# A change to a kernel

A Trainium2 kernel in raw Bass. Each change is traced through the code before it is run; then its result is given, and at the end why.

## The inputs

From the reference program:

~~~python
D_MODEL = 1024
BATCH = 1
SEQ = 512
DEPTH = 2
DEC_BATCH = 1
DEC_SEQ = 64
PAST_LEN = 128
CHUNK = 64
LEFT_CHUNKS = 8
BAND_PAST = LEFT_CHUNKS * CHUNK
BAND = BAND_PAST + CHUNK
N_HEADS = 16
HEAD_DIM = D_MODEL // N_HEADS
REL_CLIP = 128
N_REL = 2 * REL_CLIP + 1
CONV_WIDTH = 31
CONV_STATE = CONV_WIDTH - 1
N_GROUPS = 4
EXPERTS_PER_GROUP = 8
N_EXPERTS = N_GROUPS * EXPERTS_PER_GROUP
TOP_K_IN_GROUP = 2
D_EXPERT = D_MODEL // 4
N_MIXERS = 2
N_ATTN_LAYERS = (DEPTH + 1) // 2
N_CONV_LAYERS = DEPTH // 2
RMS_EPS = 1e-6
LN_EPS = 1e-5
KV_KEEP = min(BAND_PAST, PAST_LEN)
kernel_name = 'streaming_chunkattn_conformerconv_hmoe'
_drawn_inputs = setup_inputs
def setup_inputs(seed: int = 0) -> dict:
    key = jax.random.key(seed)
    ks = jax.random.split(key, 26)
    f32 = jnp.float32
    D = D_MODEL
    A, C, L = N_ATTN_LAYERS, N_CONV_LAYERS, DEPTH
    def nrm(k, shape, scale):
        return jax.random.normal(k, shape, f32) * scale
    return {
        'x_prompt': nrm(ks[0], (BATCH, SEQ, D), 1.0),
        'x_sample': nrm(ks[1], (DEC_BATCH, DEC_SEQ, D), 1.0),
        'cache_attn_k': nrm(ks[2], (A, DEC_BATCH, KV_KEEP, N_HEADS, HEAD_DIM), 1.0),
        'cache_attn_v': nrm(ks[3], (A, DEC_BATCH, KV_KEEP, N_HEADS, HEAD_DIM), 1.0),
        'cache_conv': nrm(ks[4], (C, DEC_BATCH, CONV_STATE, D), 0.5),
        'norm_mix': 1.0 + nrm(ks[5], (L, D), 0.05),
        'norm_ffn': 1.0 + nrm(ks[6], (L, D), 0.05),
        'norm_final': 1.0 + nrm(ks[7], (D,), 0.05),
        'w_qkv': nrm(ks[8], (A, D, 3 * D), D ** -0.5),
        'w_o': nrm(ks[9], (A, D, D), D ** -0.5),
        'rel_table': nrm(ks[10], (A, N_HEADS, N_REL), 0.5),
        'w_pw1': nrm(ks[11], (C, D, 2 * D), D ** -0.5),
        'b_pw1': nrm(ks[12], (C, 2 * D), 0.02),
        'w_dw': nrm(ks[13], (C, CONV_WIDTH, D), CONV_WIDTH ** -0.5),
        'b_dw': nrm(ks[14], (C, D), 0.02),
        'ln_g': 1.0 + nrm(ks[15], (C, D), 0.05),
        'ln_b': nrm(ks[16], (C, D), 0.02),
        'w_pw2': nrm(ks[17], (C, D, D), D ** -0.5),
        'b_pw2': nrm(ks[18], (C, D), 0.02),
        'w_group': nrm(ks[19], (L, D, N_GROUPS), D ** -0.5),
        'b_group': nrm(ks[20], (L, N_GROUPS), 0.01),
        'w_router': nrm(ks[21], (L, D, N_EXPERTS), D ** -0.5),
        'b_router': nrm(ks[22], (L, N_EXPERTS), 0.01),
        'w_gate': nrm(ks[23], (L, N_EXPERTS, D, D_EXPERT), D ** -0.5),
        'w_up': nrm(ks[24], (L, N_EXPERTS, D, D_EXPERT), D ** -0.5),
        'w_down': nrm(ks[25], (L, N_EXPERTS, D_EXPERT, D), D_EXPERT ** -0.5),
    }
def setup_inputs(seed=0):
    import zlib
    import numpy as np
    out = dict(_drawn_inputs(seed))
    spreads = {}
    factors = {'ln_b': 2.939}
    for name, (base, spread) in spreads.items():
        noise = np.random.default_rng([zlib.crc32(name.encode()), seed]).standard_normal(out[name].shape)
        drawn = base * np.exp(spread * noise) if base else spread * noise
        out[name] = __import__('jax').numpy.asarray(drawn.astype(out[name].dtype))
    for name, factor in factors.items():
        out[name] = (out[name] * factor).astype(out[name].dtype)
    return out
~~~

## The kernel

This version passes the check below. Parts that the changes do not touch are left out, as marked.

~~~python
from contextlib import ExitStack
import concourse.bass as bass
from concourse import mybir
F32 = mybir.dt.float32
I32 = mybir.dt.int32
ALU = mybir.AluOpType
ACT = mybir.ActivationFunctionType
AX = mybir.AxisListType
P = 128
ROWS64 = 64
BIG = 3.0e38
class Steps:
    def __init__(self, engine, sem):
        self.engine, self.sem, self.base, self.count = engine, sem, 0, 0
# ... lines 15 to 28 left out
def encoder(nc, x_prompt, x_sample, cache_attn_k, cache_attn_v, cache_conv,
# ... lines 30 to 33 left out
    SEQ, D = x_prompt.shape[1:]
    DEC = x_sample.shape[1]
    TOKENS = SEQ + DEC
    TILES = SEQ // P + 1
    rows = [P] * (TILES - 1) + [DEC]
    C = D // P
# ... lines 40 to 54 left out
    MAXQ = (TOKENS - 1) // CAP
    OVER = 2 * ((2 * TOKENS // CAP + 1) // 2)
    OPAIRS = OVER // 2
    RC = GROUPS + EXPERTS
    assert HD == CHUNK == DEC and HEADS * HD == D and KEEP == P and C == 8 and FC == 2
    SCALE = float(HD) ** -0.5
    KCOLS = SEQ + KEEP + DEC
    WIN = 2 * P
    EXT = P - 1 + WIN
    SPAN = STATE + SEQ + STATE + DEC
# ... lines 65 to 67 left out
    with ExitStack() as ctx:
# ... lines 69 to 72 left out
        psum = ctx.enter_context(nc.psum_tensor("bank", [P, 8, 512], F32))
        bank = [psum[:, i, :] for i in range(8)]
# ... lines 75 to 100 left out
        before = sb("before", [P, TILES, EXPERTS])
# ... lines 102 to 135 left out
        xt = xt_flat[:, 0:C * TOKENS].rearrange("p (c t) -> p c t", c=C)
        xf = xt_flat[:].rearrange("p (j d) -> p j d", j=TILES)
        xf_pc = xt_flat[:].rearrange("p (j q c) -> p j c q", j=TILES, c=C)
        xw = work[:, 0:C * TOKENS].rearrange("p (c t) -> p c t", c=C)
        junk = work[:, C * TOKENS:C * TOKENS + D]
# ... lines 141 to 149 left out
        part = cut(ring[:, 0, :], [W3, W3] + [TOKENS + DEC, KCOLS, (TILES + 1) * P] * 2 + [2 * SEQ])
# ... lines 151 to 160 left out
        part = cut(work[:], [PROBS * 2 * SEQ, 2 * 2 * P, 2 * P, EXT + 1])
# ... lines 162 to 165 left out
        ot = xn_flat[:, 0:C * TOKENS].rearrange("p (c t) -> p c t", c=C)
# ... lines 167 to 175 left out
        part = cut(work[:], [2 * C * P, 2 * C * P, SPAN, SPAN, TOKENS])
        wp = [part[s].rearrange("p (w c n) -> p w c n", w=2, c=C) for s in range(2)]
        u = part[2:4]
        sig = part[4]
        dw_flat = xn_flat[:, 0:C * TOKENS]
        dw = dw_flat.rearrange("p (c t) -> p c t", c=C)
# ... lines 182 to 184 left out
        SIDE = 11
        LAST_SIDE, LAST_PE = 7, 11
        LAST_DVE = LAST_SIDE + LAST_PE
# ... lines 188 to 193 left out
        side, prod = part[5:7], part[7:9]
        acc = [psum[:, b:b + 2, :].rearrange("p b k -> p (b k)")[:, 0:OUTS] for b in (4, 6)]
        GT = TOKENS // 2
# ... lines 197 to 201 left out
        tails = [a[:, C * TOKENS:C * TOKENS + 4 * P] for a in (xn_flat, xt_flat)] + [diag_flat[:]]
        diag = [tails[k // 4][:, k % 4 * P:(k % 4 + 1) * P] for k in range(LAST_PE)]
        sq = xt_flat[:, 0:C * TOKENS].rearrange("p (c t) -> p c t", c=C)
# ... lines 205 to 239 left out
        u_filled = sem("u_filled"); last_done = sem("last_done"); conv_done = sem("conv_done"); prod_done = sem("prod_done"); side_done = sem("side_done")
        last_mm = sem("last_mm"); last_ev = sem("last_ev")
        mean_mm = sem("mean_mm"); centred = sem("centred"); sq_done = sem("sq_done"); var_mm = sem("var_mm")
        var_ev = sem("var_ev"); std_done = sem("std_done"); scaled = sem("scaled"); swished = sem("swished")
# ... lines 244 to 253 left out
        def norm_dve(dve, steps, n, j):
# ... lines 255 to 261 left out
            nc.vector.scalar_tensor_tensor(out, x[0:r, j, :], ss[0:r, 2, j:j + 1], gain[0:r, 0, :], ALU.mult,
                                           ALU.mult).then_inc(normed, 1)
# ... lines 264 to 276 left out
        def turn_copy(eng, copy, n, j, half, done):
            r, at = rows[j], TILES * n + j
            if n == 1 and j == 0:
                for s in range(2):
                    eng.wait_ge(kv_out[s], 64 * PAIRS // 2 + 16)
            eng.wait_ge(turned, at + 1)
            src = bank[TURN_BANKS[at % 2][half]][:].rearrange("p (c t) -> p c t", c=4)
            dst = xw if n % 2 else xt
            copy(dst[:, 4 * half:4 * half + 4, j * P:j * P + r], src[:, :, 0:r]).then_inc(done, 1)
        def turn_act(act, n, j):
            turn_copy(act, nc.scalar.copy, n, j, 0, turn_ev_a)
# ... lines 288 to 308 left out
        def wait_x(eng, n, j):
            if n == 0:
                eng.wait_ge(x_in[j], 16)
            elif n % 2:
                eng.wait_ge(proj_ev, 2 * TILES * (n // 2) + 2 * (j + 1))
            else:
                eng.wait_ge(combined, TILES * (n // 2 - 1) + j + 1)
# ... lines 316 to 319 left out
        def project_pe(pe, l, act_t, w, ready):
# ... lines 321 to 333 left out
            def both_halves():
                pe.wait_ge(proj_ev, 2 * TILES * l + 2 * LAST - 1)
                for c in range(C):
                    for h in range(2):
                        mm = nc.tensor.matmul(bank[3][h * DEC:(h + 1) * DEC, :], act_t[:, c, SEQ:TOKENS],
# ... lines 339 to 355 left out
        def project_dve(dve, steps, l, bias_row):
            LAST = TILES - 1
            def add(j, h):
                dve.wait_ge(proj_mm, 2 * TILES * l + 2 * j + h + 1)
                r, cols = rows[j], slice(h * HALF, (h + 1) * HALF)
                src = bank[3][h * DEC:(h + 1) * DEC, :] if j == LAST else bank[3 + h][0:r, :]
# ... lines 362 to 389 left out
        def step(t):
            i = t - 1
            if i < 0:
                return None, DEC, KEEP + DEC, SEQ, SEQ
# ... lines 394 to 396 left out
        HT = TOKENS // 2
        def attn_pe(pe):
            def project(n, s, k, piece):
# ... lines 400 to 431 left out
                if piece == "v4":
                    pe.wait_ge(k_ev, 2 * n + 2)
                    for c in range(C // 2):
                        for e in range(2):
                            mm = nc.tensor.matmul(bank[1][e * DEC:(e + 1) * DEC, 0:P], xt_tile(2 * c + e, TILES - 1),
# ... lines 437 to 467 left out
            def values(n, s, k, t):
# ... lines 469 to 471 left out
                if t == 0:
# ... lines 473 to 475 left out
                    for j, m in ((TILES, KEEP), (TILES - 1, DEC)):
                        for h in range(2):
                            hd = slice(h * HD, (h + 1) * HD)
                            at = 0 if j == TILES else DEC
                            mm = nc.tensor.matmul(bank[2][hd, 0:DEC], vv[s][0:m, j, hd], pt[0:m, h, at:at + DEC],
# ... lines 481 to 492 left out
            def key_rows(n, s):
                pe.wait_ge(os_ev, n + 1)
                nc.tensor.transpose(bank[2][:, 0:P], kt[s][:, SEQ - KEEP:SEQ], ident[:, :])
                nc.tensor.transpose(bank[2][0:DEC, P:2 * P], kt[s][:, SEQ:TOKENS], ident[:, :]).then_inc(krow_mm, 1)
# ... lines 497 to 525 left out
            def first_value(j):
                pe.wait_ge(turn_ev_a, j + 1)
                pe.wait_ge(turn_ev_d, j + 1)
                if j == 0:
                    pe.wait_ge(wv_in, 16)
                    pe.sem_inc(wa_in[0], 16)
                last = j == TILES - 1
                if last:
                    for c in range(C // 2):
                        for e in range(2):
                            mm = nc.tensor.matmul(bank[4][e * DEC:(e + 1) * DEC, 0:P], xt_tile(2 * c + e, j),
# ... lines 537 to 560 left out
        def attn_act(act, steps):
# ... lines 562 to 564 left out
            def small_copy(n, s):
                act.wait_ge(small_mm, n + 1)
                nc.scalar.copy(kt[s][:, TOKENS:KCOLS], bank[2][:, P:2 * P]).then_inc(small_ev, 1)
            def key_row_copy(n, s, k):
                act.wait_ge(krow_mm, n + 1)
                act.wait_ge(kv_out[s], 64 * k + 16)
                nc.scalar.copy(k_rows[:, s, 0, :], bank[2][:, 0:P])
                nc.scalar.copy(k_rows[0:DEC, s, 1, :], bank[2][0:DEC, P:2 * P]).then_inc(krow_ev, 1)
# ... lines 573 to 580 left out
            def pt_copy(n, t):
                i, q, nk, q0, k0 = step(t)
                act.wait_ge(pt_mm, n * STEPS + t + PT_LEAD + 1)
                if i is None:
                    nc.scalar.copy(pt[:, :, 0:DEC], psum[:, 5:7, 0:DEC])
                    nc.scalar.copy(pt[0:DEC, :, DEC:2 * DEC], psum[0:DEC, 5:7, DEC:2 * DEC]).then_inc(pt_ev, 1)
                else:
                    nc.scalar.copy(pt[:, :, 0:nk], psum[:, 5:7, 0:nk]).then_inc(pt_ev, 1)
# ... lines 589 to 604 left out
            act.sem_inc(pt_ev, PT_LEAD)
            act.sem_inc(pt_mm, PT_LEAD)
            act.sem_inc(last_done, FREE)
            for m in (base, *extras):
                act.sem_inc(m.xt_ev_a, FREE)
                act.sem_inc(m.y_ev_a, FREE)
# ... lines 611 to 619 left out
        def attn_dve(dve, steps):
# ... lines 621 to 628 left out
            def value4_copy(n, s, k, b=1):
                dve.wait_ge(v4_mm, 2 * (n + 1))
                dve.wait_ge(kv_out[s], 64 * k + 16)
                rows4 = vv[s][0:DEC, TILES - 1, :]
                steps.done(V.tensor_copy(rows4, bank[b][DEC:2 * DEC, 0:P]))
                V.tensor_tensor(rows4, rows4, bank[b][0:DEC, 0:P], ALU.add).then_inc(v4_ev, 1)
            def add_bias(n, t):
# ... lines 636 to 642 left out
                if i is None:
                    V.tensor_tensor(prob[0:q, b, :, KEEP:nk], psum[0:q, 3:5, 0:DEC], here(KEEP, DEC), ALU.add)
                    V.tensor_tensor(prob[0:q, b, :, 0:KEEP], psum[0:q, 3:5, DEC:nk], here(0, KEEP),
# ... lines 646 to 656 left out
            def normalise(n, t):
# ... lines 658 to 661 left out
                for h in range(2):
                    ins = V.tensor_scalar(prob[0:q, b, h, 0:nk], prob[0:q, b, h, 0:nk], soft[0:q, b, 2, h:h + 1], None,
                                          ALU.mult)
                ins.then_inc(probs, 1)
            def sample_copy(n):
                dve.wait_ge(os_mm, n + 1)
                V.tensor_copy(xn_flat[:, dyn(n * TOKENS + SEQ, DEC)], bank[2][:, 0:DEC]).then_inc(os_ev, 1)
            def prompt_copy(n):
                dve.wait_ge(op_mm, n + 1)
                V.tensor_copy(xn_flat[:, dyn(n * TOKENS, SEQ)], bank[7][:]).then_inc(op_ev, 1)
# ... lines 672 to 687 left out
            dve.sem_inc(score_free, SC_LEAD)
            for begins_free in (op_ev, *(x for m in (base, *extras) for x in (m.xt_ev_d, m.y_ev_d, m.hid))):
                dve.sem_inc(begins_free, FREE)
# ... lines 691 to 740 left out
        def attn_pool(pool):
            def store(n, s):
# ... lines 743 to 747 left out
                for src, dst in ((k_rows[0:DEC, s, 1, :], ks_out[0, 0]), (vv[s][0:DEC, TILES - 1, :], vs_out[0, 0])):
                    pool.dma_start(heads2d(dst)[KEEP - DEC:KEEP, cols(n)], src).then_inc(kv_out[s], 16)
# ... lines 750 to 792 left out
        def choose_dve(dve, steps, l, j, part):
# ... lines 794 to 798 left out
            if part == 0:
# ... lines 800 to 802 left out
                do(V.scalar_tensor_tensor(some[:, 0:GROUPS], lg, t(0), few, ALU.is_equal, ALU.mult))
                do(V.tensor_reduce(t(1), some[:, 0:GROUPS], AX.X, ALU.max))
                do(V.tensor_scalar(pen[0:r, :], few, t(1), -BIG, ALU.not_equal, ALU.mult))
# ... lines 806 to 810 left out
            do(V.scalar_tensor_tensor(some, kept, t(2), down_iota[0:r, :], ALU.is_equal, ALU.mult))
            do(V.tensor_reduce(t(3), some, AX.X, ALU.max))
            do(V.tensor_scalar(hot[0:r, 0, j, :], down_iota[0:r, :], t(3), None, ALU.is_equal))
            do(V.scalar_tensor_tensor(second_of, hot[0:r, 0, j, :], -BIG, kept, ALU.mult, ALU.add))
            do(V.tensor_reduce(t(4), second_of, AX.X, ALU.max))
            do(V.scalar_tensor_tensor(some, second_of, t(4), down_iota[0:r, :], ALU.is_equal, ALU.mult))
# ... lines 817 to 826 left out
        def slots_dve(dve, steps, l, j):
# ... lines 828 to 832 left out
            dve.sem_inc(placed, 1)
            do(V.scalar_tensor_tensor(here, rank_sb[0:r, j, :], float(CAP), far_row[0:r, :], ALU.is_ge, ALU.mult))
            do(V.tensor_tensor(here, here, first_row[0:r, :], ALU.add))
            do(V.tensor_tensor(here, here, rank_sb[0:r, j, :], ALU.add))
            do(V.tensor_tensor(at_slot[0:r, :, j, :], hot[0:r, :, j, :], here.unsqueeze(1).to_broadcast([r, 2, EXPERTS]),
                               ALU.mult))
            do(V.tensor_reduce(slot_f[0:r, :, j], at_slot[0:r, :, j, :], AX.X, ALU.add))
            V.tensor_copy(near_slot[0:r, :, j], slot_f[0:r, :, j]).then_inc(routed, 1)
        def router_dve(dve, steps, l):
# ... lines 842 to 851 left out
            do(V.scalar_tensor_tensor(shift[:], ends[:, 0:EXPERTS], float(CAP), more_row[:], ALU.mult, ALU.add))
            do(V.tensor_tensor(place[:, 0, :, :], rank, over_tiles(first_row[:]), ALU.add))
            do(V.scalar_tensor_tensor(place[:, 1, :, :], rank, float(CAP), over_tiles(shift[:]), ALU.is_ge, ALU.mult))
            do(V.tensor_tensor(place[:, 0, :, :], place[:, 0, :, :], place[:, 1, :, :], ALU.add))
            do(V.tensor_tensor(at_slot[:], hot[:], place[:, 0, :, :].unsqueeze(1).to_broadcast([P, 2, TILES, EXPERTS]),
                               ALU.mult))
            do(V.tensor_reduce(slot_f[:], at_slot[:], AX.X, ALU.add))
            do(V.tensor_copy(slot[:], slot_f[:]))
            do(V.scalar_tensor_tensor(far_f[:], slot_f[:], float(EXPERTS * CAP), far_row[:, 0:2 * TILES].rearrange(
                "p (k j) -> p k j", k=2), ALU.is_lt, ALU.mult))
# ... lines 862 to 871 left out
            dve.sem_inc(further_known, 1)
            V.tensor_tensor(gexp[:], logits[:, :, 0:GROUPS], tok[:, 0, :].unsqueeze(2).to_broadcast([P, TILES, GROUPS]),
                            ALU.subtract).then_inc(gates_max, 1)
            V.tensor_tensor(tok[:, 6, :], tok[:, 4, :], tok[:, 2, :], ALU.subtract).then_inc(second, 1)
# ... lines 876 to 879 left out
            do(V.tensor_tensor(tok[:, 8, :], tok[:, 8, :], tok[:, 7, :], ALU.mult))
            do(V.reciprocal(gate_w[:, 0, :], tok[:, 8, :]))
            do(V.tensor_tensor(gate_w[:, 1, :], gate_w[:, 0, :], tok[:, 6, :], ALU.mult))
# ... lines 883 to 909 left out
        def combine_dve(dve, steps, l, j):
            r = rows[j]
            dve.wait_ge(gathered[j], 32 * (l + 1))
            steps.done(nc.vector.scalar_tensor_tensor(x[0:r, j, :], xn[0:r, j, :], gate_w[0:r, 0, j:j + 1],
                                                      x[0:r, j, :], ALU.mult, ALU.add))
            nc.vector.scalar_tensor_tensor(x[0:r, j, :], yg[0:r, j, :], gate_w[0:r, 1, j:j + 1],
                                           x[0:r, j, :], ALU.mult, ALU.add).then_inc(combined, 1)
# ... lines 917 to 949 left out
        def ex_turn_copy(eng, copy, m, i, s, half, done):
            eng.wait_ge(m.xt_mm, i + 1)
            copy(xte[s][:, 4 * half:4 * half + 4, :], bank[half][:].rearrange("p (c r) -> p c r", c=4)).then_inc(done, 1)
# ... lines 953 to 956 left out
        def ex_hid_dve(dve, m, i, s):
            dve.wait_ge(m.silu, i + 1)
            nc.vector.tensor_tensor(hid, sg, bank[2 + s][:, FE:2 * FE], ALU.mult).then_inc(m.hid, 1)
# ... lines 960 to 962 left out
        def ex_y_copy(eng, copy, m, i, s, k, half, done):
            eng.wait_ge(m.dn_mm, i + 1)
            if m is base:
                eng.wait_ge(m.y_out[s], 16 * k + 16)
            else:
                eng.wait_ge(m.y_free, i + FREE)
            copy(ysb[s][:, half * HALF:(half + 1) * HALF], bank[5 + half][:]).then_inc(done, 1)
        def rows_of(a, i):
            return a[dyn(i * P, P), :]
        def turns(eng, body, l):
            first = EPAIRS * l
            with eng.Fori(0, EPAIRS // 2 - 1) as it:
# ... lines 975 to 978 left out
        def extra_turns(eng, l, body):
            eng.wait_ge(further_known, l + 1)
            count = eng.value_load(over_count[0:1, 0:1], min_val=0, max_val=OPAIRS)
            with eng.If(count > 0):
                with eng.Fori(0, count) as it:
# ... lines 984 to 998 left out
        def experts_act(act, l):
            ex_turn_copy(act, nc.scalar.copy, base, EPAIRS * l, 0, 0, base.xt_ev_a)
            def body(i, s, k, local, more):
                ex_silu_act(act, base, i, s)
                if more:
                    ex_turn_copy(act, nc.scalar.copy, base, i + 1, (s + 1) % 2, 0, base.xt_ev_a)
                ex_y_copy(act, nc.scalar.copy, base, i, s, k, 0, base.y_ev_a)
            turns(act, body, l)
            extra = extras[l]
            def further(i):
                ex_turn_copy(act, nc.scalar.copy, extra, i, 0, 0, extra.xt_ev_a)
                ex_silu_act(act, extra, i, 0)
                ex_y_copy(act, nc.scalar.copy, extra, i, 0, i, 0, extra.y_ev_a)
# ... lines 1012 to 1049 left out
        def experts_sync(sp, l):
# ... lines 1051 to 1069 left out
            def extra_loads(o):
                sp.wait_ge(far_scattered, 16 * 2 * TILES * (l + 1))
                sp.dma_start(xe[0], rows_of(x_sorted, EPAIRS + o)).then_inc(extra.x_in[0], 16)
                with sp.If(tiles - 2 * o < 2):
                    sp.sem_inc(extra.gu_in[0], 32)
                    sp.sem_inc(extra.dn_in[0], 16)
# ... lines 1076 to 1085 left out
            def extra_store(o):
# ... lines 1087 to 1090 left out
                sp.sem_inc(extra.y_free, 1)
            sp.sem_inc(extra.y_free, FREE)
# ... lines 1093 to 1110 left out
            sp.sem_inc(extra_end, 1)
        def conv_load(sp, cc, s):
            wp1 = w_pw1[0].rearrange("(p c) n -> p c n", c=C)
            for w in range(2):
                sp.dma_start(wp[s][:, w, :, :], wp1[:, :, dyn(w * D + cc * P, P)]).then_inc(wp_in[s], 16)
        def conv_first(sp):
            sp.dma_start(raw[0:TAPS, :], w_dw[0]).then_inc(raw_in, 16)
            for n, row in enumerate((b_dw[0], ln_g[0], ln_b[0], b_pw1[0, 0:D], b_pw1[0, D:2 * D])):
                sp.dma_start(raw[TAPS + n:TAPS + n + 1, :], row.rearrange("(a n) -> a n", a=1)).then_inc(raw_in, 16)
            sp.dma_start(conv_cache, cache_conv[0, 0]).then_inc(cache_in, 16)
            sp.wait_ge(gathered[TILES - 2], 32)
            for s in range(2):
                conv_load(sp, s, s)
        def conv_sync(sp):
            sp.wait_ge(combined, TILES)
            sp.dma_start(w2, w_pw2[0].rearrange("(c p) n -> p c n", p=P)).then_inc(w2_in, 16)
            first_loads(sp, 1, 0)
            with sp.Fori(0, C // 2 - 1) as it:
                for s in range(2):
                    sp.wait_ge(glu_mm, 4 * it + 2 * s + 2)
                    conv_load(sp, 2 * it + s + 2, s)
        def conv_small_pe(pe):
            pe.wait_ge(raw_in, 16 * 6)
            for c in range(C):
                mm = nc.tensor.transpose(bank[5][:, c * NV:(c + 1) * NV], raw[0:NV, c * P:(c + 1) * P], ident[0:NV, 0:NV])
            mm.then_inc(raw_mm, 1)
            pe.wait_ge(cache_in, 16)
            for c in range(C):
                mm = nc.tensor.transpose(bank[6][:, c * STATE:(c + 1) * STATE], conv_cache[0:STATE, c * P:(c + 1) * P],
                                         ident[0:STATE, 0:STATE])
            mm.then_inc(raw_mm, 1)
        def conv_pe(pe):
            conv_small_pe(pe)
            pe.wait_ge(turn_ev_a, TILES * 3)
            pe.wait_ge(turn_ev_d, TILES * 3)
            def glu(n, s, k):
                for h in range(2):
                    if h == 0:
                        pe.wait_ge(wp_in[s], 32 * (k + 1))
                    pe.wait_ge(glu_done, 2 * n + h - 1 + GLU_LEAD)
                    for w in range(2):
                        for c in range(C):
                            mm = nc.tensor.matmul(bank[2 * h + w][:, 0:GT], wp[s][:, w, c, :], xt[:, c, h * GT:(h + 1) * GT],
                                                  start=c == 0, stop=c == C - 1)
                    mm.then_inc(glu_mm, 1)
            pe.wait_ge(raw_ev, 2)
            glu(0, 0, 0)
            with pe.Fori(0, C // 2 - 1) as it:
                for s in range(2):
                    glu(2 * it + s + 1, 1 - s, it + s)
            glu(C - 1, 1, C // 2 - 1)
            def mean(c):
                nc.tensor.matmul(bank[0][:], mean_w[:], dw[:, c, 0:SEQ], start=c == 0, stop=c == C - 1)
                return nc.tensor.matmul(bank[1][:, 0:DEC], mean_w[:], dw[:, c, SEQ:TOKENS], start=c == 0, stop=c == C - 1)
            def last_tap(k):
                t = LAST_SIDE + k
                nc.tensor.matmul(bank[2][:], diag[k], u[1][:, t:t + SEQ], start=k == 0, stop=k == LAST_PE - 1)
                return nc.tensor.matmul(bank[3][:, 0:DEC], diag[k], u[1][:, t + OUTS - DEC:t + OUTS],
                                        start=k == 0, stop=k == LAST_PE - 1)
            pe.wait_ge(glu_done, 2 * C - 1 + GLU_LEAD)
            for c in range(C - 2):
                pe.wait_ge(side_done, SIDE * (c + 1) + SIDE_LEAD)
                mean(c)
            pe.wait_ge(glu_done, 2 * C + GLU_LEAD)
            for k in range(LAST_PE):
                mm = last_tap(k)
            mm.then_inc(mean_mm, 1)
            pe.wait_ge(side_done, SIDE * (C - 1) + SIDE_LEAD)
            mean(C - 2)
            pe.wait_ge(conv_done, C + CONV_LEAD)
            mm = mean(C - 1)
            mm.then_inc(mean_mm, 1)
            pe.wait_ge(last_done, C + FREE)
            for c in range(C):
                mm = nc.tensor.transpose(bank[2 + c // 4][0:2 * STATE, (c % 4) * P:(c % 4 + 1) * P], last_u[:, c, :], ident[:])
            mm.then_inc(last_mm, 1)
            for c in range(C):
                pe.wait_ge(sq_done, c + 1)
                nc.tensor.matmul(bank[6][:], mean_w[:], sq[:, c, 0:SEQ], start=c == 0, stop=c == C - 1)
                mm = nc.tensor.matmul(bank[7][:, 0:DEC], mean_w[:], sq[:, c, SEQ:TOKENS], start=c == 0, stop=c == C - 1)
# ... lines 1191 to 1196 stand in the diff
            act.wait_ge(raw_mm, 2)
            nc.scalar.copy(state, bank[6][:, 0:C * STATE].rearrange("p (c k) -> p c k", c=C)).then_inc(raw_ev, 1)
            act.wait_ge(raw_ev, 2)
            def fill(n, s):
                act.wait_ge(conv_done, n - 1 + CONV_LEAD)
                nc.scalar.copy(cvec[s], chan_flat[:, dyn(n * NV, NV)])
                nc.scalar.copy(u[s][:, STATE + SEQ:2 * STATE + SEQ],
                               state_flat[:, dyn(n * STATE, STATE)]).then_inc(u_filled, 1)
                act.wait_ge(u_filled, n + 1)
            def gate(n, s, h):
                act.wait_ge(glu_mm, 2 * n + h + 1)
                act.wait_ge(glu_done, 2 * n + h - 1 + GLU_LEAD)
                nc.scalar.activation(sig[:, h * GT:(h + 1) * GT], bank[2 * h + 1][:, 0:GT], ACT.Sigmoid,
                                     bias=cvec[s][:, TAPS + 4:TAPS + 5]).then_inc(sig_done, 1)
            def last(n, s):
                act.wait_ge(glu_done, 2 * n + 2 + GLU_LEAD)
                nc.scalar.copy(last_flat[:, dyn(2 * n * STATE, STATE)], u[s][:, SEQ:SEQ + STATE])
                nc.scalar.copy(last_flat[:, dyn((2 * n + 1) * STATE, STATE)], u[s][:, SPAN - STATE:SPAN]).then_inc(last_done, 1)
            def products(n, s, some):
                for m in some:
                    if m == 0:
                        act.wait_ge(side_done, SIDE * (n - 1) + SIDE_LEAD)
                    else:
                        act.wait_ge(side_done, SIDE * n + (m - 3 if m < 3 else m - 2) + SIDE_LEAD)
                    out = side[s] if m == 0 else prod[turn(s, m)]
                    nc.scalar.activation(out, u[s][:, m:m + OUTS], ACT.Copy, scale=cvec[s][:, m:m + 1]).then_inc(prod_done, 1)
            act.sem_inc(side_done, SIDE_LEAD)
            fill(0, 0)
            for h in range(2):
                gate(0, 0, h)
            def chunk(n, s, more):
                last(n, s)
                if not more:
                    products(n, s, range(LAST_SIDE))
                    return
                products(n, s, range(SIDE // 2))
                fill(n + 1, 1 - s)
                gate(n + 1, 1 - s, 0)
                products(n, s, range(SIDE // 2, SIDE))
                gate(n + 1, 1 - s, 1)
            with act.Fori(0, C // 2 - 1) as it:
                for s in range(2):
                    chunk(2 * it + s, s, True)
            for s in range(2):
                chunk(C - 2 + s, s, s == 0)
            act.wait_ge(last_mm, 1)
# ... lines 1243 to 1258 stand in the diff
        def turn(s, m):
            return (s * (SIDE - 1) + m - 1) % 2
        def conv_pool(pool):
            def chunk(n, s, more):
                for m in range(1, SIDE if more else LAST_SIDE):
                    if m > 1:
                        pool.wait_ge(side_done, SIDE * n + m - 1 + SIDE_LEAD)
                    pool.wait_ge(prod_done, SIDE * n + m + 1 + PROD_LEAD)
                    pool.tensor_tensor(side[s], side[s], prod[turn(s, m)], ALU.add).then_inc(side_done, 1)
                if not more:
                    return
                pool.wait_ge(side_done, SIDE * n + SIDE - 1 + SIDE_LEAD)
                pool.wait_ge(conv_done, n + 1 + CONV_LEAD)
                for at, end, m in ((0, SEQ, SEQ), (SEQ, OUTS, DEC)):
                    out = xn_flat[:, dyn(n * TOKENS + at, m)]
                    ins = pool.tensor_tensor(out, out, side[s][:, end - m:end], ALU.add)
                ins.then_inc(side_done, 1)
            with pool.Fori(0, C // 2 - 1) as it:
                for s in range(2):
# ... lines 1278 to 1283 stand in the diff
            V = nc.vector
            dve.sem_inc(conv_done, CONV_LEAD)
            dve.sem_inc(glu_done, GLU_LEAD)
            dve.sem_inc(prod_done, PROD_LEAD)
            for s in range(2):
                steps.done(V.memset(u[s][:, 0:STATE], 0.0))
            def gated(n, s, h):
                a = cvec[s][:, TAPS + 3:TAPS + 4]
                if h == 0:
                    dve.wait_ge(u_filled, n + 1)
                    dve.wait_ge(prod_done, SIDE * (n - 1) + PROD_LEAD)
                dve.wait_ge(sig_done, 2 * n + h + 1)
                if h == 0:
                    V.scalar_tensor_tensor(u[s][:, STATE:STATE + GT], bank[0][:, 0:GT], a, sig[:, 0:GT],
                                           ALU.add, ALU.mult).then_inc(glu_done, 1)
                    return
                V.scalar_tensor_tensor(u[s][:, STATE + GT:STATE + SEQ], bank[2][:, 0:SEQ - GT], a, sig[:, GT:SEQ], ALU.add,
                                       ALU.mult)
                V.scalar_tensor_tensor(u[s][:, SPAN - DEC:SPAN], bank[2][:, SEQ - GT:GT], a, sig[:, SEQ:TOKENS],
                                       ALU.add, ALU.mult).then_inc(glu_done, 1)
                dve.wait_ge(glu_done, 2 * n + 2 + GLU_LEAD)
            def taps(n, s, more):
                first = SIDE if more else LAST_DVE
                w = lambda t: cvec[s][:, t:t + 1]
                src = lambda t: u[s][:, t:t + OUTS]
                dve.wait_ge(conv_done, n + CONV_LEAD)
                steps.done(V.tensor_scalar(acc[0], src(first), w(first), cvec[s][:, TAPS:TAPS + 1], ALU.mult, ALU.add))
                steps.behind(V.tensor_scalar(acc[1], src(first + 1), w(first + 1), None, ALU.mult))
                for t in range(first + 2, TAPS - 1):
                    a = acc[(t - first) % 2]
                    steps.behind(V.scalar_tensor_tensor(a, src(t), w(t), a, ALU.mult, ALU.add))
                    if more and t == (SIDE + TAPS) // 2:
                        gated(n + 1, 1 - s, 0)
                t, left = TAPS - 1, acc[(TAPS - 2 - first) % 2]
                a = acc[(t - first) % 2]
                outs = [(xn_flat[:, dyn(n * TOKENS + at, m)], slice(end - m, end), m)
                        for at, end, m in ((0, SEQ, SEQ), (SEQ, OUTS, DEC))]
                for out, cut_, m in outs:
                    ins = V.scalar_tensor_tensor(out, u[s][:, t + cut_.start:t + cut_.stop], w(t), a[:, cut_], ALU.mult, ALU.add)
                steps.done(ins)
                for out, cut_, m in outs:
                    ins = V.tensor_tensor(out, out, left[:, cut_], ALU.add)
                if more:
                    ins.then_inc(conv_done, 1)
                    gated(n + 1, 1 - s, 1)
                    return
                steps.done(ins)
                dve.wait_ge(side_done, SIDE * n + LAST_SIDE - 1 + SIDE_LEAD)
                for out, cut_, m in outs:
                    ins = V.tensor_tensor(out, out, side[s][:, cut_], ALU.add)
                steps.done(ins)
                dve.wait_ge(mean_mm, 1)
                for (out, cut_, m), b in zip(outs, (2, 3)):
                    ins = V.tensor_tensor(out, out, bank[b][:, 0:m], ALU.add)
                ins.then_inc(conv_done, 1)
            dve.wait_ge(raw_ev, 2)
            for k in range(LAST_PE):
                t = LAST_SIDE + k
                ins = V.tensor_scalar(diag[k], ident[:], chan[:, C - 1, t:t + 1], None, ALU.mult)
            steps.done(ins)
            for h in range(2):
                gated(0, 0, h)
            PER = 2 * (TAPS - SIDE)
            with dve.Fori(0, C // 2 - 1) as it:
                steps.enter(it, PER)
                for s in range(2):
                    taps(2 * it + s, s, True)
            steps.leave(C // 2 - 1, PER)
# ... lines 1352 to 1363 stand in the diff
        CONSTS = 5
        block = ctx.enter_context(nc.Block())
        @block.sync
        def _(sp):
            sp.dma_start(rel_sb[:, P - 1:P - 1 + WIN],
                         rel_rev[0, :, 0:WIN].unsqueeze(0).to_broadcast([COPIES, HEADS, WIN])).then_inc(rel_in, 16)
            for j in range(TILES):
                src = x_prompt[0, j * P:(j + 1) * P, :] if j < TILES - 1 else x_sample[0]
                sp.dma_start(x[0:rows[j], j, :], src).then_inc(x_in[j], 16)
                if j == 0:
                    sp.dma_start(gain[:, 0, :], broadcast(norm_mix[0])).then_inc(gain_in, 16)
            attn_sync(sp)
            for l in range(LAYERS):
                if l == 1:
                    conv_first(sp)
                sp.wait_ge(normed, TILES * (2 * l + 1))
                sp.dma_start(gain[:, 0, :], broadcast(norm_ffn[l])).then_inc(gain_in, 16)
                for src, dst in ((w_group[l], router_w[:, :, 0:GROUPS]), (w_router[l], router_w[:, :, GROUPS:RC])):
                    sp.dma_start(dst, src.rearrange("(p c) n -> p c n", c=C)).then_inc(small_in, 16)
                for src, dst in ((b_group[l], router_b[:, 0:GROUPS]), (b_router[l], router_b[:, GROUPS:RC])):
                    sp.dma_start(dst, broadcast(src)).then_inc(small_in, 16)
                if l == 1:
                    conv_sync(sp)
                    sp.wait_ge(conv_done, C + CONV_LEAD)
                    sp.dma_start(b2, broadcast(b_pw2[0])).then_inc(b2_in, 16)
                    sp.wait_ge(last_ev, 1)
                    sp.dma_start(cp_out[0, 0], last_rows[0:STATE, :]).then_inc(out_done, 16)
                    sp.dma_start(cs_out[0, 0], last_rows[STATE:2 * STATE, :]).then_inc(out_done, 16)
                    sp.wait_ge(out_done, 32)
                if l == 0:
                    first_loads(sp, l, 0)
                first_loads(sp, l, 1)
                experts_sync(sp, l)
                sp.dma_start(gain[:, 0, :], broadcast(norm_mix[l + 1] if l + 1 < LAYERS else norm_final)).then_inc(gain_in, 16)
            for j in range(TILES):
                sp.wait_ge(normed, TILES * 2 * LAYERS + j + 1)
                dst = y_prompt[0, j * P:(j + 1) * P, :] if j < TILES - 1 else y_sample[0]
                sp.dma_start(dst, xn[0:rows[j], j, :]).then_inc(out_done, 16)
            sp.wait_ge(out_done, 16 * (TILES + 2))
        @block.gpsimd
        def _(pool):
            steps = Steps(pool, pool_steps)
            steps.done(pool.memset(eps[:], 1e-6))
            steps.done(pool.memset(ln_eps[:], 1e-5))
            pool.sem_inc(consts, 1)
            for t, fill, cmp, pat, mult, b in ((ident, 1.0, ALU.not_equal, [[-1, P]], 1, 0),):
                steps.done(pool.memset(t[:], 0.0))
                pool.affine_select(out=t[:], in_=t[:], compare_op=cmp, fill=fill, base=b, pattern=pat,
                                   channel_multiplier=mult).then_inc(consts, 1)
            pool.wait_ge(rel_in, 16)
            pool.tensor_copy(rel_sb[:, 0:P - 1], rel_sb[:, P - 1:P].to_broadcast([P, P - 1])).then_inc(rel_ext, 1)
            steps.done(pool.memset(ones[:], 1.0))
            steps.done(pool.affine_select(out=lower[:], in_=ones[:], compare_op=ALU.is_gt, fill=0.0, base=0,
                                          pattern=[[1, P]], channel_multiplier=-1))
            steps.done(pool.memset(mean_w[:], 1.0 / D))
            steps.done(pool.memset(gain[:, 1, :], 0.0))
            for s in range(2):
                steps.done(pool.memset(qt[s][:, TOKENS:TOKENS + DEC], 0.0))
            steps.done(pool.memset(logits[:], 0.0))
            steps.done(pool.iota(down_i[:], [[-1, EXPERTS]], base=EXPERTS, channel_multiplier=0))
            steps.done(pool.iota(up_i[:], [[1, OVER + EXPERTS]], base=0, channel_multiplier=0))
            steps.done(pool.tensor_copy(down_iota[:], down_i[:]))
            steps.done(pool.tensor_copy(orow[:], up_i[:, 0:OVER]))
            steps.done(pool.tensor_scalar(first_row[:], up_i[:, 0:EXPERTS], float(CAP), None, ALU.mult))
            steps.done(pool.tensor_scalar(more_row[:], down_iota[:], -1.0, float(CAP), ALU.add, ALU.mult))
            steps.done(pool.tensor_scalar(qrow[:], orow[:, 1:1 + MAXQ], float(CAP), None, ALU.mult))
            for t in (zero_e, hot, picked, tok):
                steps.done(pool.memset(t[:], 0.0))
            steps.done(pool.memset(ends[:, 0:1], 0.0))
            steps.done(pool.memset(far_row[:], float(2 * SLOTS)))
            pool.sem_inc(consts, CONSTS - 2)
            pool.dma_start(heads2d(ks_out[0, 0])[0:KEEP - DEC, :], heads2d(cache_attn_k[0, 0])[DEC:KEEP, :]).then_inc(kv_out[0], 16)
            pool.dma_start(heads2d(vs_out[0, 0])[0:KEEP - DEC, :], heads2d(cache_attn_v[0, 0])[DEC:KEEP, :]).then_inc(kv_out[1], 16)
            attn_pool(pool)
            for l in range(LAYERS):
                if l == 1:
                    conv_pool(pool)
                scatter_pool(pool, l)
                gather_pool(pool, l)
        @block.scalar
# ... lines 1444 to 1487 left out
def kernel(**inputs):
# ... lines 1489 to 1491 left out
    shapes = {k: tuple(v.shape) for k, v in inputs.items()}
# ... lines 1493 to 1509 left out
    return tuple(r.results[0][f"out_{i}"] for i in range(len(outs)))
~~~

## The check

Each version is built for the chip and then run in the instruction-level simulator with its race detector on. The run must end, and the outputs must be finite and agree with the reference within bounds. A version can fail by a data race, a semaphore race, a deadlock, NaN or inf, wrong values, a read of memory that it has not written, or a refusal by the build. The simulator fills memory that was never written with NaN and refuses most reads of bytes that still belong to an earlier tile.

## Change 1, to the kernel above

~~~diff
--- before.py
+++ after.py
@@ -1191,6 +1191,12 @@
             mm.then_inc(var_mm, 1)
             pe.wait_ge(w2_in, 16)
             project_pe(pe, 1, dw, w2, swished)
+        mean_sb = prod[0][:, 0:TOKENS]
+        def wait_chunk(eng, by_vector, c, phase):
+            if c in POOL_CHUNKS:
+                eng.wait_ge(side_done, SIDE_LEAD + SIDE * (C - 1) + LAST_SIDE - 1 + len(POOL_CHUNKS) * phase + POOL_CHUNKS.index(c) + 1)
+            else:
+                eng.wait_ge(by_vector, VECTOR_CHUNKS.index(c) + 1)
         def conv_act(act, steps):
             act.wait_ge(raw_mm, 1)
             nc.scalar.copy(chan, bank[5][:, 0:C * NV].rearrange("p (c v) -> p c v", c=C)).then_inc(raw_ev, 1)
@@ -1243,16 +1249,21 @@
             for h in range(2):
                 ins = nc.scalar.copy(last_rows[0:2 * STATE, h * HALF:(h + 1) * HALF], bank[2 + h][0:2 * STATE, :])
             ins.then_inc(last_ev, 1)
+            act.wait_ge(mean_mm, 2)
+            nc.scalar.copy(mean_sb[:, 0:SEQ], bank[0][:])
+            nc.scalar.copy(mean_sb[:, SEQ:TOKENS], bank[1][:, 0:DEC]).then_inc(prod_done, 1)
             for c in range(C):
-                act.wait_ge(centred, c + 1)
+                wait_chunk(act, centred, c, 0)
                 nc.scalar.activation(sq[:, c, :], dw[:, c, :], ACT.Square).then_inc(sq_done, 1)
             act.wait_ge(var_mm, 1)
             nc.scalar.activation(sig[:, 0:SEQ], bank[6][:], ACT.Sqrt, bias=ln_eps[:])
             nc.scalar.activation(sig[:, SEQ:TOKENS], bank[7][:, 0:DEC], ACT.Sqrt, bias=ln_eps[:]).then_inc(std_done, 1)
             for c in range(C):
-                act.wait_ge(scaled, c + 1)
+                wait_chunk(act, scaled, c, 1)
                 nc.scalar.activation(dw[:, c, :], dw[:, c, :], ACT.Silu, bias=chan[:, c, TAPS + 2:TAPS + 3],
                                      scale=chan[:, c, TAPS + 1:TAPS + 2]).then_inc(swished, 1)
+        POOL_CHUNKS = (3, 5, 7)
+        VECTOR_CHUNKS = tuple(c for c in range(C) if c not in POOL_CHUNKS)
         CONV_LEAD = 2
         GLU_LEAD = 2
         PROD_LEAD = SIDE_LEAD = 2 * SIDE
@@ -1278,6 +1289,13 @@
                     chunk(2 * it + s, s, True)
             for s in range(2):
                 chunk(C - 2 + s, s, s == 0)
+            pool.wait_ge(prod_done, SIDE * (C - 1) + LAST_SIDE + PROD_LEAD + 1)
+            for c in POOL_CHUNKS:
+                pool.tensor_tensor(dw[:, c, :], dw[:, c, :], mean_sb, ALU.subtract).then_inc(side_done, 1)
+            pool.wait_ge(conv_done, C + CONV_LEAD + 1)
+            pool.wait_ge(sq_done, C)
+            for c in POOL_CHUNKS:
+                pool.tensor_tensor(dw[:, c, :], dw[:, c, :], sig[:], ALU.mult).then_inc(side_done, 1)
         conv_cache = rest[0:STATE, acc_at:acc_at + D]
         last_rows = raw
         def conv_dve(dve, steps):
@@ -1352,12 +1370,13 @@
             for s in range(2):
                 taps(C - 2 + s, s, s == 0)
             dve.wait_ge(mean_mm, 2)
-            for c in range(C):
+            for c in VECTOR_CHUNKS:
                 V.tensor_tensor(dw[:, c, 0:SEQ], dw[:, c, 0:SEQ], bank[0][:], ALU.subtract)
                 V.tensor_tensor(dw[:, c, SEQ:TOKENS], dw[:, c, SEQ:TOKENS], bank[1][:, 0:DEC], ALU.subtract).then_inc(centred, 1)
             dve.wait_ge(std_done, 1)
             steps.done(V.reciprocal(sig[:], sig[:]))
-            for c in range(C):
+            dve.sem_inc(conv_done, 1)
+            for c in VECTOR_CHUNKS:
                 V.tensor_tensor(dw[:, c, :], dw[:, c, :], sig[:], ALU.mult).then_inc(scaled, 1)
             dve.wait_ge(b2_in, 16)
             project_dve(dve, steps, 1, b2)
~~~

### Trace

1. The diff, in order.
 - `mean_sb = prod[0][:, 0:TOKENS]` is a new view of an SBUF product buffer. `wait_chunk` is a new helper over `side_done` and `centred`/`scaled`.
 - `conv_act`: after `last_ev`, ACT waits for `mean_mm` 2 and copies banks 0 and 1 to `mean_sb`, adding one to `prod_done`. The Square and Silu loops use `wait_chunk`.
 - `POOL_CHUNKS = (3, 5, 7)`, and `VECTOR_CHUNKS` becomes (0, 1, 2, 4, 6).
 - `conv_pool`: three subtracts on `dw` with `mean_sb`, then three multiplies with `sig`. There are six more `side_done` increments and waits on `prod_done`, `conv_done` and `sq_done`.
 - `conv_dve`: both loops cover only `VECTOR_CHUNKS`, and `conv_done` gains one after the reciprocal.

2. Names and shapes. TOKENS = 576 and SPAN = 30+512+30+64 = 636. The tap slices `u[s][:, m:m + OUTS]` reach the end of the span at `m` = 30, since `last_tap` and `cut_` end at OUTS, so OUTS = 606. The 576 columns of `mean_sb` fit `prod[0]`, and `sig` has TOKENS columns. `POOL_CHUNKS` is bound after `conv_act` is defined but before the Block bodies call it, so the closure finds it. The new Pool operands are `dw`, `mean_sb` and `sig`, all SBUF; the Trainium skill bars GpSimd only from PSUM, and the mean is moved out of PSUM by ACT first. That is legal.

3. `prod_done`: can Pool's wait be met early, or never? DVE gives 22. ACT gives 11 for chunks 0 to 6, which is 77, and 7 for the last chunk: 106. The new copy makes 107. Pool waits for 11*7+7+22+1 = 107. All increments are needed, and the last belongs to the copy of the 64-column tail. ACT issues the 512-column copy before it on its FIFO queue, and the same form (two copies, one increment) publishes `cvec` and `u`. The count closes exactly.

4. `side_done`: lead 22. Chunks 0 to 6 give 10 from the `m` loop plus 1 from the sum, 77 in all; the last gives `m` = 1 to 6, or 6. The total is 105. DVE's last wait is 77+6+22 = 105, and PE's last is 77+22 = 99; neither needs a new increment. Phase 0 gives 106, 107, 108 for chunks 3, 5, 7. `wait_chunk` computes 22+77+6+0+index+1, the same three. Phase 1 gives 109, 110, 111, and the formula with 3*1 gives the same. Increments come from Pool alone after ACT's lead, so no other increment can meet these waits.

5. `centred` and `scaled`: chunk 0 waits for 1, chunk 2 for 3, chunk 4 for 4, chunk 6 for 5. DVE makes five increments of each. No printed wait still asks for 8.

6. `conv_done`: lead 2 plus eight chunks is 10. PE and SP wait for C+2 = 10, before the new increment. Pool waits for 11. The increment follows `steps.done(V.reciprocal(sig[:], sig[:]))`. The body of `Steps` is left out; elsewhere `done` separates dependent vector operations, so it holds the queue until completion. Pool reads the finished `sig`.

7. Who touched `prod[0]` last before ACT overwrites it? In chunk 7, `s` = 1 and `turn(1, m)` = (10+m-1)%2, so Pool reads `prod[0]` at m = 1, 3, 5. The chain is Pool's `side_done` 105, DVE's wait for 105, `conv_done` 10, PE's wait for 10, `mean(C-1)`, `mean_mm` 2, ACT's wait. The copies therefore follow every product read, including m = 6 on `prod[1]`.

8. `dw` at phase 0. Chunk 7 is written by DVE before `conv_done` 10, and chunks 3 and 5 by DVE and Pool earlier. PE reads all chunks in the mean matmuls, finished at `mean_mm` 2. Pool's 107 rests on ACT's copy behind `mean_mm` 2, so both the writes and the matmul reads are ordered ahead of Pool's in-place subtract. Chunk slices are disjoint from DVE's.

9. `dw` at phase 1. ACT's Square reads chunk c; Pool waits for `sq_done` 8, all of them. DVE waits for `std_done`, which follows `var_mm`, itself behind all eight squares. Pool rewrites chunks it wrote in phase 0. The skill warns that Pool instructions do not order different Q7 cores, but both operations are elementwise on the same partitions, and the Square wait also lies between. ACT's Silu of chunk 3 waits for 109. Nothing is read early.

10. Is there a cycle? ACT's copy needs `mean_mm` 2 (PE), which needs only DVE's chunk work. PE's `last_mm` needs `last_done` and comes before the copy. Pool then gives 106. ACT squares 0, 1, 2, then 3 and on, and Pool never waits for a square before its three subtracts. PE takes squares in order, ACT makes `std_done`, DVE the reciprocal and `conv_done` 11, Pool the multiplies, ACT `swished` 8. The projection follows. Every wait points backward, so no deadlock.

11. Banks 0 and 1. Both engines are released by `mean_mm` 2: DVE reads `bank[0][:]` for each of its five chunks, while ACT runs `nc.scalar.copy(mean_sb[:, 0:SEQ], bank[0][:])` after the `last_rows` copies. Nothing orders these reads. DVE needs about 0.6 µs per 512-column read and more for the tails, about 4 µs for five chunks. ACT first waits for eight transposes and two 512-column copies, so overlap is likely. The Trainium skill's PSUM page says ScalarE-read with VectorE-read on one bank and quadrant does raise `PSUM_COLLISION` on the chip. As a memory race, though, both are reads, and no value depends on their order. Whether the simulator's detector counts a read against a read is not settled by the code. This stays open as the main risk.

12. A later writer of banks 0 and 1? Turns and experts come after the projection's first matmuls, which need `swished` 8, which ACT issues after its copy. A later write of `sig` through `junk` likewise waits for the projection, and ACT's Silu waits for 111 put Pool's reads ahead of that.

13. Could a DMA overwrite `mean_sb`? SP loads `b2` after `conv_done` 10, and `first_loads(sp, l, 1)` after `last_ev` and `out_done` 32. ACT raises `last_ev` before the copy, so neither that wait nor the one for `conv_done` 10 would by itself order a load whose target shares `prod[0]` behind the copy. The layouts of `b2`, `prod` and the expert weights are in omitted lines. `conv_cache` at `rest[..., acc_at:acc_at+D]` takes 1024 columns, less than the 1212 of two 606-column buffers, which would fit `side` alone. No printed line places `prod` under a late load, so no fault can be laid here.

14. Values. Pool subtracts the same mean and multiplies by the same reciprocal in fp32 as DVE. The eight chunks are covered once in each phase: 0, 1, 2, 4, 6 and 3, 5, 7.

15. Weighing. Counts close at 107, 105 to 111 and 11, and data orders close through `mean_mm` 2, `sq_done` 8 and the reciprocal. The riskiest new access is ACT's read of bank 0 beside DVE's; by data both are reads, and PE's writes are closed off by `act.wait_ge(mean_mm, 2)`. The second risk is the unseen place of `prod[0]` against late loads. The forecast is a pass, with a data race reported as a bank conflict as the likeliest alternative.

Verdict before the run: it passes the check (chance of passing: 66 in 100).

### Result

The version failed with a data race.

~~~text
PsumBankConflict: PSUM bank conflict (core 0): Activation READ(bank) and the earlier DVE READ(bank) both use PSUM bank 0, partitions 0-31, and nothing orders them: the earlier instruction is DVE instruction #782 and engine Activation is only synchronized with DVE instructions through #773.
Prior Instruction I-3544 : DVE TensorTensor out=[dt.float32@xn_flat_set+3456:[[5120, 128], [1, 512]]] in=[dt.float32@xn_flat_set+3456:[[5120, 128], [1, 512]], dt.float32@bank_set:[[4096, 128], [1, 512]]] op=AluOpType.subtract 
Current Instruction I-2026 : ACT TensorCopy wait:S[mean_mm]>=2 out=[dt.float32@ring_set+22772:[[24576, 128], [1, 512]]] in=[dt.float32@bank_set:[[4096, 128], [1, 512]]] 
~~~

## Trying a fix

Step 11 found it. The message pairs ACT's I-2026, the copy from bank 0, with DVE's earlier subtract I-3544 (#782); ACT is synchronized only through #773. DVE must wait for `prod_done` 107, which covers the copies of banks 0 and 1.

~~~diff
--- before.py
+++ after.py
@@ -1371,4 +1371,5 @@
                 taps(C - 2 + s, s, s == 0)
             dve.wait_ge(mean_mm, 2)
+            dve.wait_ge(prod_done, SIDE * (C - 1) + LAST_SIDE + PROD_LEAD + 1)
             for c in VECTOR_CHUNKS:
                 V.tensor_tensor(dw[:, c, 0:SEQ], dw[:, c, 0:SEQ], bank[0][:], ALU.subtract)
~~~

The wait for 107 is met only by ACT's second copy, so DVE's reads of both banks follow ACT's. Those copies need `last_mm` and `mean_mm` 2, neither of which needs a centred chunk, so no cycle appears. No later increment of `prod_done` disturbs the count. The remaining risk is a fault hidden behind this one, mainly the `b2` load if it shares bytes with `prod[0]`; its place is left out. A pass is likely. Chance of passing: 83 in 100.

The patched version passed the check.

The run confirms that the wait for `prod_done` 107 orders ACT's two copies before DVE's subtracts, and that no second fault was hidden in the simulator; the patched version was not run on a chip. The patch cures the fault. It gives up the overlap of DVE's subtracts with ACT's copies, the `last_rows` ones included. The try says that DVE must wait; the rule asks only for an order, and ACT's two copies waiting for `centred` 5 would order the pair the other way round.

## Why change 1 failed

The deciding rule is that two engines on one PSUM bank and quadrant need an order, even read against read. The check applies it, and the Trainium skill's PSUM page states it. Before the change no printed ACT line read bank 0 or 1 in this phase, so DVE's subtracts needed only `mean_mm` 2.

A chip would be harmed if the reads overlap: the PSUM page measured ScalarE-read with VectorE-read raising `PSUM_COLLISION`, mostly with wrong data (this kernel on a chip: not run).

The trace in hindsight. Step 11 found the exact pair, wrote "Nothing orders these reads" and cited the collision rule. It then discounted the fault with "both are reads, and no value depends on their order" and left open whether the detector counts a read against a read. The PSUM page includes reads against reads, so the missing order should have decided the forecast against a pass; the run shows that the detector applies the same rule. "No value depends on their order" also does not clear the pair on a chip, where the page reports wrong data from colliding reads. Step 15 named the pair as the riskiest access and still forecast a pass, again because both are reads. It is right that `act.wait_ge(mean_mm, 2)` closes off PE's writes, but that wait does nothing between ACT and DVE.

Step 13's second risk, a late load over `prod[0]`, was not reported. In the patched version ACT still writes `prod[0]` there and the patch changes no wait of the `b2` or expert loads, yet it passed, so the simulator finds no such fault in it; the places of those loads are in lines left out. The counts in steps 3 to 6 (107, 105 to 111, 5 and 11) recount correctly. Step 10 is wrong that `mean_mm` 2 "needs only DVE's chunk work": it also rests on Pool's sums and ACT's products, as the chain in step 7 shows for Pool. None of these waits for the new copies, so its finding of no deadlock holds.

To carry over. When a change gives a second engine an access, even a read, to a PSUM bank and quadrant that another engine still reads or writes, look for waits that order the two accesses, directly or through a third engine; a shared wait on the matmul that filled the bank orders neither against the other.
